# A change to a kernel

A Trainium2 kernel in raw Bass. Each change is traced through the code before it is run; then its result is given, and at the end why.

## The inputs

From the reference program:

~~~python
D_MODEL = 1024
BATCH = 1
SEQ = 256
DEPTH = 2
N_META = 16
CHUNK = 128
D_MIX = D_MODEL
RET_HEADS = 4
RET_DK = 128
RET_DV = 128
RET_WIDTH = RET_HEADS * RET_DV
RET_THETA = 10000.0
DIFF_HEADS = 4
DIFF_D = 64
DIFF_DV = 2 * DIFF_D
DIFF_WIDTH = DIFF_HEADS * DIFF_DV
ROPE_THETA = 500000.0
ROPE_DIMS = DIFF_D // 4
D_FF = 2816
EPS = 1e-6
IN_SIZES = (
    RET_HEADS * RET_DK,
    RET_HEADS * RET_DK,
    RET_WIDTH,
    RET_WIDTH,
    DIFF_HEADS * 2 * DIFF_D,
    DIFF_HEADS * 2 * DIFF_D,
    DIFF_WIDTH,
)
D_IN = sum(IN_SIZES)
DEPTH_2 = 1
GRID_W = 64
CTX_LEN = 256
HEAD_DIM = 64
A_WIDTH = D_MODEL // 4
A_HEADS = A_WIDTH // HEAD_DIM
A_CHUNK = 128
B_WIDTH = D_MODEL // 2
B_HEADS = B_WIDTH // HEAD_DIM
B_KV_HEADS = 2
B_GROUP = B_HEADS // B_KV_HEADS
B_KV_WIDTH = B_KV_HEADS * HEAD_DIM
Q_BLOCK = 128
ROPE_AXIS_DIM = HEAD_DIM // 2
ROPE_BASE = 10000.0
C_WIDTH = D_MODEL // 4
C_HEADS = C_WIDTH // HEAD_DIM
C_CHUNK = 64
MIX_WIDTH = A_WIDTH + B_WIDTH + C_WIDTH
def setup_inputs(seed=0):
    out = dict(first_inputs(seed))
    for name, value in second_inputs(seed + 1).items():
        if name != "x":
            out[name + "_2"] = value
    return out
def setup_inputs(seed=0):
    import zlib
    import numpy as np
    out = dict(_drawn_inputs(seed))
    spreads = {}
    factors = {'ctx_2': 3.681,
     'norm1_w_2': 8.0,
     'b_s_2': 8.0,
     'q_norm_w_2': 8.0,
     'k_norm_w_2': 8.0,
     'hgrn_norm_w_2': 8.0,
     'norm2_w_2': 6.037,
     'b_grp_2': 7.973,
     'b_exp_2': 26.775}
    for name, (base, spread) in spreads.items():
        noise = np.random.default_rng([zlib.crc32(name.encode()), seed]).standard_normal(out[name].shape)
        drawn = base * np.exp(spread * noise) if base else spread * noise
        out[name] = __import__('jax').numpy.asarray(drawn.astype(out[name].dtype))
    for name, factor in factors.items():
        out[name] = (out[name] * factor).astype(out[name].dtype)
    return out
~~~

## The kernel

This version passes the check below. Parts that the changes do not touch are left out, as marked.

~~~python
import math
from contextlib import ExitStack
import numpy as np
import concourse.bass as bass
from concourse import mybir
P = 128
D = 1024
C = D // P
META, SEQ = 16, 256
T = META + SEQ
DEPTH = 2
FF = 2816
F = FF // P
HEADS = 4
TT = [(0, 128), (128, 128), (256, 16)]
EPS = 1e-6
LAMBDA_INIT = [0.8 - 0.6 * math.exp(-0.3 * l) for l in range(DEPTH)]
SLOT = 2048
# ... lines 19 to 27 stand in the diff
ARENA = 20304
# ... lines 29 to 36 stand in the diff
BIG_SLOTS = 6
PAIRS = E // 2
CAP = P // 2
PASSES = 256 // CAP
# ... lines 41 to 43 left out
LEVELS = [64, 32, 16, 8, 4, 2, 1]
VEC = {}
def _columns(table, items):
    at = 0
# ... lines 48 to 56 left out
DEC = sum(T - t for t, _ in TT)
# ... lines 58 to 66 left out
        at, n = CON[name]
# ... lines 68 to 97 left out
        for t0, n in TT:
# ... lines 99 to 116 left out
def build(nc, stream_ffn, stream_in, stream_out, stream_mod, stream_in2, stream_out2, stream_expert,
# ... lines 118 to 120 left out
    with ExitStack() as ctx:
        def sb(name, shape, dt=fp32):
            return ctx.enter_context(nc.sbuf_tensor(name, shape, dt))
        def sem(name):
            return ctx.enter_context(nc.semaphore(name))
        ring = sb("ring", [P, 12 * SLOT])
# ... lines 127 to 131 left out
        small = sb("small", [P, 640])
        ps = ctx.enter_context(nc.psum_tensor("ps", [P, 8, 512], fp32))
        def cut(tensor, at, *shape):
            n = int(np.prod(shape))
            piece = tensor[:, at:at + n]
            if len(shape) == 1:
                return piece
            names = "abcd"[:len(shape)]
            sizes = dict(zip(names[1:], shape[1:]))
            return piece.rearrange(f"p ({' '.join(names)}) -> p {' '.join(names)}", **sizes)
        def layout(tensor, at, items):
            found = {}
            for name, *shape in items:
                found[name] = cut(tensor, at, *shape)
                at += int(np.prod(shape))
            assert at <= tensor.shape[1], (at, tensor.shape)
            return found
        def V(name, *shape):
            at, n = VEC[name]
            return cut(vec, at, *(shape or (n,)))
# ... lines 152 to 154 left out
        def slot(s, *shape):
            return cut(ring, s * SLOT, *shape)
# ... lines 157 to 175 left out
        s_buf, e_buf, a_buf, aT_buf = m["s"], m["e"], m["a"], m["aT"]
# ... lines 177 to 190 left out
        slot_done = sem("slot_done")
# ... lines 192 to 200 left out
        scores_ready, masked_ready, max_ready, exp_ready, attn_ready, attn_turned, attnT_ready = (
# ... lines 202 to 209 left out
        b0 = 2 * C * T
# ... lines 211 to 238 left out
        h2t, xs, ye, selT = m["h2t"], m["xs"], m["ye"], m["selT"]
# ... lines 240 to 245 left out
        R = m
# ... lines 247 to 258 stand in the diff
        proj2_evac, gates_ready, scans_ready, decays_ready, kd_ready, kd_turned, kdT_ready, states_summed, state_ready, qx_ready = (
            sem(x) for x in ("proj2_evac", "gates_ready", "scans_ready", "decays_ready", "kd_ready", "kd_turned", "kdT_ready",
                             "states_summed", "state_ready", "qx_ready"))
        diff_ready, level_exp_ready, level_ready, gram_ready, gram_used = (
            sem(x) for x in ("diff_ready", "level_exp_ready", "level_ready", "gram_ready", "gram_used"))
        o2_ready, o2_sq_ready, o2_sum_ready, o2_std_ready = (sem(x) for x in ("o2_ready", "o2_sq_ready", "o2_sum_ready", "o2_std_ready"))
        v_ss_ready, v_std_ready, v_normed, mlp_mixed = (sem(x) for x in ("v_ss_ready", "v_std_ready", "v_normed", "mlp_mixed"))
        qk_sq_ready, qk_sum_ready, qk_std_ready, qk_normed, qk_swapped, qk_ready = (
            sem(x) for x in ("qk_sq_ready", "qk_sum_ready", "qk_std_ready", "qk_normed", "qk_swapped", "qk_ready"))
# ... lines 268 to 275 left out
        hid_turned, hidT_ready, sel_turned, selT_ready, down_ready, ye_ready, big_done, experts_done, out_ready = (
            sem(x) for x in ("hid_turned", "hidT_ready", "sel_turned", "selT_ready", "down_ready", "ye_ready", "big_done", "experts_done", "out_ready"))
        TAIL = DEPTH * MIX_SLOTS
        N_LEVELS = len(LEVELS) + 2
        UNITS = [(j, hh, i) for j in range(4) for i in range(2) for hh in range(2)]
        ident, ones, half_ones = K("ident"), K("ones"), K("half_ones")
# ... lines 282 to 294 left out
        def _(sp):
# ... lines 296 to 298 left out
            def fill(s, src):
                sp.dma_start(slot(s, SLOT)[:, :src.shape[-1]], src).then_inc(slot_full[s], 16)
            def split_away(n):
                sp.wait_ge(split_ready, 2 * n + 2)
            with sp.Fori(0, DEPTH) as l:
                used = l * MIX_SLOTS
                for i in range(2):
# ... lines 306 to 318 left out
                    for q in range(MIX_SLOTS):
                        if q < NS:
# ... lines 321 to 345 stand in the diff
                    for b in range(BIG_SLOTS):
                        sp.wait_ge(big_done, (pass_ * PAIRS + pair) * BIG_SLOTS + b + 1)
                        sp.dma_start(cut(ring, b * BIG, BIG), stream_expert[pair, b, :, :]).then_inc(big_full[b], 16)
# ... lines 349 to 358 left out
        def _(pe):
# ... lines 360 to 362 left out
            def slot_loaded(s, round_):
                pe.wait_ge(slot_full[s], round_ * 16 + 16)
# ... lines 365 to 373 left out
            def ffn(f, n):
                norm_sum(n, sq)
                with pe.Fori(0, GU_SLOTS // NS) as it:
                    for j in range(NS):
                        if j == 0:
                            pe.wait_ge(xn_ready, f * C + C)
                        pe.wait_ge(gate_up_used, f * F + it * NS + j + 1)
                        for k in range(2):
                            i = 2 * j + k
                            pe.wait_ge(split_ready, f * HALVES + it * PER_ROUND + i + 1 + SPLIT_CREDITS)
                            w = w_split[split_of(i)[0]]
                            for c in range(C):
                                last = product(ps[:, 2 * (j % 4) + k, 0:T], w, c, xn_hi[:, c], xn_lo[:, c], c == 0, c == C - 1)
                            last.then_inc(split_used, 1)
                at = f * HALVES + 2 * GU_SLOTS
                for i in range(F):
                    pe.wait_ge(split_ready, at + i + 1 + SPLIT_CREDITS)
                    pe.wait_ge(hid_split_ready, f * F + i + 1)
                    w = w_split[split_of(i)[0]]
                    hid_at = hid_part(i)
                    if i == 0:
                        pe.wait_ge(gate_up_used, f * F + F + 2)
                    last_pair = 2 * ((NS - 1) % 4)
                    others = [o for o in range(C) if o not in (last_pair, last_pair + 1)]
                    for o in others + [last_pair, last_pair + 1] if i == 0 else range(C):
                        if i == 0 and o == last_pair:
                            pe.wait_ge(gate_up_used, f * F + F + 3)
                        last = product(ps[:, o, 0:T], w, o, xn_hi[:, hid_at], xn_lo[:, hid_at], i == 0, i == F - 1)
# ... lines 402 to 407 stand in the diff
                done = []
                def features(q, tile):
                    slot_loaded(q % NS, round_ + q // NS)
                    w = slot(q % NS, 2, C, P)
# ... lines 412 to 462 left out
                def scores(u):
                    hd, t = divmod(u, 3)
                    t0, nt = TT[t]
                    for g in range(2):
                        rows = slice(64 * g, 64 * g + 64)
                        last = pe.matmul(ps[0:nt, 2 * (u % 2) + g, 0:t0 + nt], rot[rows, hd, t0:t0 + nt],
                                         rot[rows, 4 + hd, 0:t0 + nt], start=True, stop=True)
                    last.then_inc(scores_ready, 1)
# ... lines 471 to 481 stand in the diff
                    pe.wait_ge(attnT_ready, l * 12 + 3 * hd + 3)
                    if hd >= 1:
                        pe.wait_ge(diff_sq_ready, l * 4 + hd)
                    for b, (b0, nb) in enumerate(TT):
# ... lines 486 to 492 left out
                    pe.matmul(ps[:, 7, 0:T], ones, osq, start=True, stop=True).then_inc(diff_sum_ready, 1)
# ... lines 494 to 504 stand in the diff
                pe.wait_ge(masked_ready, l * 12 + 12)
# ... lines 506 to 515 left out
                for hd in range(HEADS):
# ... lines 517 to 528 left out
                    pe.matmul(ps[:, 3, 0:T], ones, o_buf, start=True, stop=True).then_inc(ret_mean_ready, 1)
                    pe.wait_ge(ret_sq_ready, l * 4 + hd + 1)
# ... lines 531 to 537 stand in the diff
                        last = pe.matmul(ps[:, o, 0:T], w[:, c], y[:, c], start=c == 0, stop=c == C - 1)
                    last.then_inc(slot_done, 1)
            with pe.Fori(0, DEPTH) as l:
                ffn(2 * l, 3 * l)
# ... lines 542 to 559 stand in the diff
            pe.wait_ge(x2n_ready, 1)
            job = 0
            def bank():
                nonlocal job
                if job >= 8:
                    pe.wait_ge(proj2_evac, job - 7)
# ... lines 566 to 572 stand in the diff
                    at = i * n if together else 0
                    for c in range(C):
# ... lines 575 to 581 stand in the diff
                    at = t * n % 512
                    for c in range(C):
                        last = pe.matmul(ps[:, b, at:at + n], x2n[:, c, t * P:t * P + P], w[:, c], start=c == 0, stop=c == C - 1)
                last.then_inc(slot_done, 1)
# ... lines 586 to 611 left out
            for n in range(N_LEVELS):
# ... lines 613 to 616 left out
                for d in range(2):
                    for i in range(2):
                        for c in range(2):
                            for hh in range(2):
                                rows = slice(64 * hh, 64 * hh + 64)
# ... lines 622 to 640 left out
            for i in range(2):
                for hh in range(2):
                    rows = slice(64 * hh, 64 * hh + 64)
# ... lines 644 to 673 left out
            def scores2(n):
                j, hh, i = UNITS[n]
                rows = slice(64 * hh, 64 * hh + 64)
# ... lines 677 to 702 left out
                    values2(n - 1)
# ... lines 704 to 710 stand in the diff
            for c in range(C):
# ... lines 712 to 747 left out
            def experts(pass_):
                gather(pass_ * (PAIRS + 1))
                with pe.Fori(0, PAIRS) as pair:
# ... lines 751 to 768 stand in the diff
                    pe.wait_ge(e_hid_ready, n + 1)
                    for f in range(FE // P):
                        last = pe.matmul(ps[:, 4, f * P:f * P + P], e_hid[:, f * P:f * P + P], ident, start=True, stop=True)
                    last.then_inc(hid_turned, 1)
                    pe.wait_ge(sel_gate_ready, n + 1)
                    for t in range(2):
                        last = pe.matmul(ps[:, 5, t * P:t * P + P], sel_gate[:, t], ident, start=True, stop=True)
                    last.then_inc(sel_turned, 1)
# ... lines 777 to 794 stand in the diff
            with pe.If(pe.value_load(most[0:1, 0:1], min_val=0, max_val=SEQ) > CAP):
# ... lines 796 to 799 left out
        def _(act):
# ... lines 801 to 816 left out
            def ffn(f, n, loaded):
                norm(n, sq, std)
                weights_hi(f, 0, 0, loaded)
                for c in range(C):
                    act.wait_ge(xn32_ready, f * C + c + 1)
                    nc.scalar.activation(xn_hi[:, c], xn32[:, c], ACT.Copy).then_inc(xn_hi_ready, 1)
                with act.Fori(0, GU_SLOTS // NS) as it:
                    for j in range(NS):
                        nxt = (j + 1) % NS
                        weights_hi(f, it + (j + 1) // NS, nxt, loaded + it + (j + 1) // NS)
                        act.wait_ge(split_used, f * HALVES + it * PER_ROUND + 2 * j + 1 + USED_CREDITS)
                        nc.scalar.activation(gate_act[:, j % 4], ps[:, 2 * (j % 4), 0:T], ACT.Silu).then_inc(gate_act_ready, 1)
                def hidden_hi(i):
                    act.wait_ge(gate_up_used, f * F + i + 1 + 3)
                    act.wait_ge(split_used, f * HALVES + 2 * GU_SLOTS + max(0, i + 1 - C) + USED_CREDITS)
                    nc.scalar.activation(xn_hi[:, hid_part(i)], hid[:, i], ACT.Copy).then_inc(hid_hi_ready, 1)
                for j in range(DOWN_SLOTS):
                    for k in range(2):
# ... lines 835 to 840 stand in the diff
                    act.wait_ge(slot_done, slots + q + 1)
                    for i in range(tile, tile + 2):
                        if i < 16:
                            if i >= 4:
                                act.wait_ge(rot_ready, l * 16 + i - 3)
                            nc.scalar.activation(raw[:, i % 4], ps[:, i % 4, 0:T], ACT.Copy).then_inc(proj_evac, 1)
# ... lines 847 to 860 left out
                def turned(u):
                    hd, t = divmod(u, 3)
                    t0, nt = TT[t]
                    act.wait_ge(attn_turned, l * 12 + u + 1)
                    if t == 0 and hd >= 2:
# ... lines 866 to 874 stand in the diff
                    if hd >= 1:
                        act.wait_ge(mixed_ready, l * 8 + hd)
                    nc.scalar.activation(o_buf, ps[:, 6, 0:T], ACT.Copy)
                    nc.scalar.activation(osq, ps[:, 6, 0:T], ACT.Square).then_inc(diff_sq_ready, 1)
                    act.wait_ge(diff_sum_ready, l * 4 + hd + 1)
                    nc.scalar.activation(ostd, ps[:, 7, 0:T], ACT.Sqrt, bias=eps, scale=1.0 / P).then_inc(diff_std_ready, 1)
                for u in range(12):
                    nt = TT[u % 3][1]
                    n_keys = TT[u % 3][0] + nt
                    act.wait_ge(max_ready, l * 12 + u + 1)
                    for g in range(2):
                        last = nc.scalar.activation(e_buf[0:nt, u % 2, g, 0:n_keys], s_buf[0:nt, u % 2, g, 0:n_keys], ACT.Exp,
                                                    bias=neg_max[0:nt, u % 2, g:g + 1], accum_out=e_sum[0:nt, u % 2, g:g + 1])
                    last.then_inc(exp_ready, 1)
                    if u >= 1:
# ... lines 890 to 895 stand in the diff
                    act.wait_ge(ret_o_ready, l * 4 + hd + 1)
                    act.wait_ge(mixed_ready, l * 8 + 4 + hd)
                    nc.scalar.activation(o_buf, ps[:, 2, 0:T], ACT.Copy).then_inc(ret_o_evac, 1)
# ... lines 899 to 901 left out
                    nc.scalar.activation(ostd, ps[:, 7, 0:T], ACT.Sqrt, bias=eps, scale=1.0 / P).then_inc(ret_std_ready, 1)
            with act.Fori(0, DEPTH) as l:
                ffn(2 * l, 3 * l, l * ROUNDS)
# ... lines 905 to 910 stand in the diff
                if c >= 4:
# ... lines 912 to 914 left out
            nc.scalar.activation(std2, ps[:, 2, 0:KEYS], ACT.Sqrt, bias=eps, scale=1.0 / D).then_inc(std2_ready, 1)
# ... lines 916 to 922 stand in the diff
            def flat(a):
                return a.rearrange("p a b -> p (a b)")
            evac(0, (z[:, 0], KEYS, ACT.Copy), (z[:, 1], KEYS, ACT.Copy))
            evac(1, (z[:, 2], KEYS, ACT.Copy), (z[:, 3], KEYS, ACT.Copy))
# ... lines 927 to 959 left out
            for i in range(2):
                for hh in range(2):
                    rows = slice(64 * hh, 64 * hh + 64)
# ... lines 963 to 1001 left out
            nc.scalar.activation(h2t.rearrange("p t d -> p (t d)"), ps[:, 4:8, :].rearrange("p b n -> p (b n)"), ACT.Copy).then_inc(h2t_ready, 1)
            def gathered_tokens(n):
                for half in range(2):
                    act.wait_ge(gathered, 2 * n + half + 1)
                    nc.scalar.activation(xs[:, 4 * half:4 * half + 4], ps[:, 6 + half, 0:512].rearrange("p (c s) -> p c s", s=P), ACT.Copy).then_inc(xs_ready, 1)
            def experts(pass_):
# ... lines 1008 to 1014 stand in the diff
                    nc.scalar.activation(hidT, ps[:, 4, 0:FE].rearrange("p (f s) -> p f s", s=P), ACT.Copy).then_inc(hidT_ready, 1)
                    act.wait_ge(sel_turned, n + 1)
                    nc.scalar.activation(selT, ps[:, 5, 0:SEQ], ACT.Copy).then_inc(selT_ready, 1)
                    act.wait_ge(down_ready, n + 1)
                    nc.scalar.activation(ye[:, 0:512], ps[:, 6, 0:512], ACT.Copy).then_inc(ye_ready, 1)
                    act.wait_ge(big_done, n * BIG_SLOTS + 2 * BIG_SLOTS)
                    nc.scalar.activation(ye[:, 512:D], ps[:, 7, 0:512], ACT.Copy).then_inc(ye_ready, 1)
# ... lines 1022 to 1027 left out
        def _(dve):
# ... lines 1029 to 1033 left out
            nc.vector.tensor_reduce(lam_dot, prod, AX.X, ALU.add).then_inc(lam_dots_ready, 1)
            dve.wait_ge(lam_exp_ready, 1)
            for l in range(DEPTH):
                nc.vector.tensor_tensor(neglam[:, l:l + 1], lam_dot[:, 2 * l + 1:2 * l + 2], lam_dot[:, 2 * l:2 * l + 1], ALU.subtract)
                nc.vector.tensor_scalar(sub_w[:, l:l + 1], V("subln")[:, l:l + 1], 1.0 - LAMBDA_INIT[l], None, ALU.mult)
            dve.drain()
# ... lines 1040 to 1045 stand in the diff
            def norm(n, std_from, rstd_to, to, ready):
# ... lines 1047 to 1049 left out
                for c in range(C):
                    nc.vector.scalar_tensor_tensor(to[:, c], h[:, c], V("norms")[:, bass.ds(n * C + c, 1)], rstd_to, ALU.mult, ALU.mult).then_inc(ready, 1)
            def residual(ready, scale):
                for o in range(C):
                    ready(o)
                    nc.vector.scalar_tensor_tensor(h[:, o], ps[:, o, 0:T], scale, h[:, o], ALU.mult, ALU.add).then_inc(h_ready, 1)
# ... lines 1056 to 1060 left out
            def ffn(f, n):
                weights_lo(f, 0, 0)
                norm(n, std, rstd, xn32, xn32_ready)
                for c in range(C):
                    dve.wait_ge(xn_hi_ready, f * C + c + 1)
                    nc.vector.tensor_tensor(xn_lo[:, c], xn32[:, c], xn_hi[:, c].bitcast(fp32), ALU.subtract).then_inc(xn_ready, 1)
                with dve.Fori(0, GU_SLOTS // NS) as it:
                    for j in range(NS):
                        weights_lo(f, it + (j + 1) // NS, (j + 1) % NS)
                        dve.wait_ge(gate_act_ready, f * F + it * NS + j + 1)
                        dve.wait_ge(split_used, f * HALVES + it * PER_ROUND + 2 * j + 2 + USED_CREDITS)
                        to = cut(arena, rest, F * T)[:, bass.ds(it * (NS * T) + j * T, T)]
                        nc.vector.tensor_tensor(to, gate_act[:, j % 4], ps[:, 2 * (j % 4) + 1, 0:T], ALU.mult).then_inc(gate_up_used, 1)
                def hidden_lo(i):
                    dve.wait_ge(hid_hi_ready, f * F + i + 1)
                    at = hid_part(i)
                    nc.vector.tensor_tensor(xn_lo[:, at], hid[:, i], xn_hi[:, at].bitcast(fp32), ALU.subtract).then_inc(hid_split_ready, 1)
                dve.drain()
                for j in range(DOWN_SLOTS):
                    for k in range(2):
                        hidden_lo(2 * j + k)
                    if j + 1 < DOWN_SLOTS:
                        weights_lo(f, 2, j + 1)
                def ready(o):
                    if o < C - 1:
                        dve.wait_ge(y_ready, f * (C - 1) + o + 1)
# ... lines 1087 to 1092 stand in the diff
                    table = "diff" if i < 8 else "ret"
# ... lines 1094 to 1098 left out
                    nc.vector.tensor_tensor(rot[:, i], t_cos[:, i % 2], t_sin[:, i % 2], ALU.add).then_inc(rot_ready, 1)
                def masked(u):
                    t0, nt = TT[u % 3]
# ... lines 1102 to 1111 left out
                def combine(u):
                    t0, nt = TT[u % 3]
# ... lines 1114 to 1122 left out
                    nc.vector.scalar_tensor_tensor(a_buf[0:nt, u % 2, 0:n_keys], e_buf[0:nt, u % 2, 1, 0:n_keys], neg_r[0:nt, u % 2:u % 2 + 1],
                                                   a_buf[0:nt, u % 2, 0:n_keys], ALU.mult, ALU.add).then_inc(attn_ready, 1)
                def diff_norm(hd):
# ... lines 1126 to 1128 left out
                    nc.vector.scalar_tensor_tensor(y[:, 4 + hd], o_buf, sub_w[:, bass.ds(l, 1)], orstd, ALU.mult, ALU.mult).then_inc(mixed_ready, 1)
# ... lines 1130 to 1135 stand in the diff
                combine(11)
                diff_norm(3)
                def decayed(hd):
# ... lines 1139 to 1142 left out
                    wide = DEC - META
# ... lines 1144 to 1146 left out
                for hd in range(HEADS):
# ... lines 1148 to 1150 left out
                    nc.vector.scalar_tensor_tensor(oc, ps[:, 3, 0:T], -1.0 / P, o_buf, ALU.mult, ALU.add).then_inc(ret_centred, 1)
                    dve.wait_ge(ret_std_ready, l * 4 + hd + 1)
                    nc.vector.reciprocal(orstd, ostd)
                    dve.drain()
# ... lines 1155 to 1161 stand in the diff
                ffn(2 * l + 1, 3 * l + 2)
            def wide(a, n, m):
                return a.unsqueeze(2).to_broadcast([P, n, m])
            def flat(a):
                return a.rearrange("p a b -> p (a b)")
            dve.wait_ge(std_ready, 3 * DEPTH + 1)
            nc.vector.reciprocal(rstd, std)
# ... lines 1169 to 1177 stand in the diff
            nc.vector.reciprocal(rstd2, std2)
            dve.drain()
            for c in range(C):
                nc.vector.tensor_tensor(scaled2[:, c % 2], raw2[:, c], rstd2, ALU.mult)
                dve.drain()
                for i in range(2):
                    half = slice(i * SEQ, i * SEQ + SEQ)
# ... lines 1185 to 1200 left out
            dve.wait_ge(decays_ready, 2)
# ... lines 1202 to 1208 stand in the diff
                    dve.wait_ge(gram_ready, n - 1)
                half = LEVELS[n] if n < len(LEVELS) else P
                for d in range(2):
                    b = flat(decay_b[:, 2 * d:2 * d + 2]).rearrange("p (b m) -> p b m", m=2 * half)
                    to = flat(lev[:, n % 2, 2 * d:2 * d + 2]).rearrange("p (b m) -> p b m", m=2 * half)
# ... lines 1214 to 1216 left out
            def level(n):
                dve.wait_ge(level_exp_ready, n + 1)
                half = LEVELS[n] if n < len(LEVELS) else P
                for d in range(2):
                    to = lev[:, n % 2, 2 * d:2 * d + 2].rearrange("p i (b s m) -> p i b s m", s=2, m=half)
# ... lines 1222 to 1294 left out
            def out2(n):
                j, hh, i = UNITS[n]
                rows = slice(64 * hh, 64 * hh + 64)
# ... lines 1298 to 1300 left out
            for n in range(len(UNITS)):
# ... lines 1302 to 1310 left out
                if n >= 1:
# ... lines 1312 to 1318 stand in the diff
            dve.drain()
            for c in range(C):
                nc.vector.scalar_tensor_tensor(h2[:, c], x2[:, c], a2[:, c:c + 1], rstd3, ALU.mult, ALU.mult)
# ... lines 1322 to 1418 left out
def tiles(w, rows, cols):
    lead = w.shape[:-2]
    w = w.reshape(*lead, rows, P, cols, P)
    n = len(lead)
    return w.transpose(*range(n), n + 2, n + 1, n, n + 3)
def by_feature(a):
    return a.reshape(-1, P).T
def lay_out(x, meta_tokens, ffn1_norm, ffn1_w_gate, ffn1_w_up, ffn1_w_down, mix_norm, w_in, ret_gn_w, diff_subln_w,
# ... lines 1427 to 1431 left out
    ffn = np.empty((2 * DEPTH, GU_SLOTS + DOWN_SLOTS, P, SLOT), f)
    for l in range(DEPTH):
        for i, (g, u, d) in enumerate(((ffn1_w_gate, ffn1_w_up, ffn1_w_down), (ffn2_w_gate, ffn2_w_up, ffn2_w_down))):
            to = ffn[2 * l + i]
# ... lines 1436 to 1442 left out
    def rows(w, first, n):
        return w[:, first:first + n].reshape(C, P, n).transpose(1, 0, 2).reshape(P, -1)
    win = np.empty((DEPTH, IN_SLOTS, P, SLOT), f)
    for l in range(DEPTH):
        w = w_in[l]
        q = 0
        for first in (16, 18, 20, 22, "dv", 0, 2, 4, 6, "rv", 12, 14):
            if isinstance(first, str):
                v = rows(w, (24 if first == "dv" else 8) * P, 512)
                win[l, q], win[l, q + 1] = v[:, :SLOT], v[:, SLOT:]
                q += 2
            else:
# ... lines 1455 to 1461 stand in the diff
    twice = np.concatenate([key, key], 2).reshape(D, 256)
    for q, a in enumerate((features(w, 12), features(w, 14), rows(w, 2048, 256), features(w, 10), features(twice, 0),
                           rows(w, 1152, 128), features(w, 4), features(w, 6), features(w, 0), rows(w, 256, 256), features(w, 18))):
        in2[q, :, :a.shape[1]] = a
# ... lines 1466 to 1473 stand in the diff
        at, n = VEC[name]
        vec[:, at:at + n] = np.asarray(a).reshape(-1, n)
    norms = np.stack([np.stack([ffn1_norm[l], mix_norm[l], ffn2_norm[l]]) for l in range(DEPTH)])
# ... lines 1477 to 1509 left out
~~~

## The check

Each version is built for the chip and then run in the instruction-level simulator with its race detector on. The run must end, and the outputs must be finite and agree with the reference within bounds. A version can fail by a data race, a semaphore race, a deadlock, NaN or inf, wrong values, a read of memory that it has not written, or a refusal by the build. The simulator fills memory that was never written with NaN and refuses most reads of bytes that still belong to an earlier tile.

## Change 1, to the kernel above

~~~diff
--- before.py
+++ after.py
@@ -19,9 +19,11 @@
 NS = 11
 GU_SLOTS, DOWN_SLOTS = F, F // 2
 IN_SLOTS, OUT_SLOTS = 14, 8
-LAYER_SLOTS = 2 * (GU_SLOTS + DOWN_SLOTS) + IN_SLOTS + OUT_SLOTS
+MOD_SLOTS, MOD_MIX = 24, 11
+MOD_COLS = SLOT // C
+LAYER_SLOTS = 2 * (GU_SLOTS + DOWN_SLOTS) + IN_SLOTS + MOD_MIX + OUT_SLOTS
 FFN_SLOTS = GU_SLOTS + DOWN_SLOTS
-MIX_SLOTS = IN_SLOTS + OUT_SLOTS
+MIX_SLOTS = IN_SLOTS + MOD_MIX + OUT_SLOTS
 HALF = SLOT // 2
 PER_ROUND = 2 * NS
 HALVES = 2 * FFN_SLOTS
@@ -29,8 +31,9 @@
 SPLITS = 4
 ROUNDS = LAYER_SLOTS // NS
 assert LAYER_SLOTS % NS == 0 and (GU_SLOTS + DOWN_SLOTS) % NS == 0
-MOD_SLOTS, IN2_SLOTS = 24, 11
-TAIL_SLOTS = MOD_SLOTS + IN2_SLOTS + OUT_SLOTS
+IN2_SLOTS = 11
+MOD_TAIL = MOD_SLOTS - DEPTH * MOD_MIX
+TAIL_SLOTS = MOD_TAIL + IN2_SLOTS + OUT_SLOTS
 E, FE = 32, 512
 GROUPS, PER_GROUP = 4, 8
 BIG = 4096
@@ -247,12 +250,15 @@
         most = ctx.enter_context(nc.sbuf_tensor("most", [P, 1], mybir.dt.int32))
         w_r = cut(con, CON["decay"][0], C, GROUPS + E)
         w_sp = cut(vec, VEC["lam"][0], HEADS, P)
-        m = layout(small, 64, [("mod", 48, 2), ("a1", C, 2), ("a2", C), ("cc", C, 2), ("ss", 8), ("vstd", 8), ("vr", 8),
-                               ("amax", 2), ("anm", 2), ("asum", 2), ("arsum", 2)])
+        MOD_AT = 64
+        m = layout(small, MOD_AT, [("mod", 48, 2), ("a1", C, 2), ("a2", C), ("cc", C, 2), ("ss", 8), ("vstd", 8), ("vr", 8),
+                               ("amax", 2), ("anm", 2), ("asum", 2), ("arsum", 2), ("modrow", MOD_COLS)])
+        mod_row = m["modrow"][0:2]
         mod, a1, a2, cc, v_ss, v_std, v_rstd = (m[x] for x in ("mod", "a1", "a2", "cc", "ss", "vstd", "vr"))
         a_max, a_nmax, a_sum, a_rsum = (m[x] for x in ("amax", "anm", "asum", "arsum"))
         SH1, SC1, G1, SH2, SC2, G2 = (slice(C * i, C * i + C) for i in range(6))
         big_full = [sem(f"big_full{b}") for b in range(BIG_SLOTS)]
+        mod_row_ready, mod_turned, mod_ready = sem("mod_row_ready"), sem("mod_turned"), sem("mod_ready")
         ctx_loaded, router_loaded, spatial_loaded = sem("ctx_loaded"), sem("router_loaded"), sem("spatial_loaded")
         cc_ready, x_ready, sq2_ready, sq2_used, std2_ready, x2n_ready = (
             sem(x) for x in ("cc_ready", "x_ready", "sq2_ready", "sq2_used", "std2_ready", "x2n_ready"))
@@ -321,25 +327,30 @@
                             split_away(first + FFN_SLOTS + q)
                         else:
                             sp.wait_ge(slot_done, used + q - NS + 1)
-                        fill(q % NS, stream_in[l, q, :, :] if q < IN_SLOTS else stream_out[l, q - IN_SLOTS, :, :])
+                        if q < IN_SLOTS:
+                            fill(q % NS, stream_in[l, q, :, :])
+                        elif q < IN_SLOTS + MOD_MIX:
+                            fill(q % NS, stream_mod[l * MOD_MIX + (q - IN_SLOTS), :, :])
+                        else:
+                            fill(q % NS, stream_out[l, q - IN_SLOTS - MOD_MIX, :, :])
             def tail_fill(q, src):
                 if q < NS:
                     split_away(2 * DEPTH * FFN_SLOTS + q)
                 else:
                     sp.wait_ge(slot_done, TAIL + q - NS + 1)
                 fill(q % NS, src)
-            for q in range(MOD_SLOTS):
-                tail_fill(q, stream_mod[q, :, :])
-                if q == 2:
+            for q in range(MOD_TAIL):
+                tail_fill(q, stream_mod[DEPTH * MOD_MIX + q, :, :])
+            for q in range(IN2_SLOTS):
+                if q == NS - MOD_TAIL:
                     sp.wait_ge(lam_exp_ready, 1)
                     sp.dma_start(w_sp, w_spatial).then_inc(spatial_loaded, 16)
                     sp.wait_ge(h_ready, 7 * C)
                     sp.dma_start(raw2[:, :, SEQ:KEYS], ctx_in).then_inc(ctx_loaded, 16)
                     sp.dma_start(w_r, w_router).then_inc(router_loaded, 16)
-            for q in range(IN2_SLOTS):
-                tail_fill(MOD_SLOTS + q, stream_in2[q, :, :])
+                tail_fill(MOD_TAIL + q, stream_in2[q, :, :])
             for q in range(OUT_SLOTS):
-                tail_fill(MOD_SLOTS + IN2_SLOTS + q, stream_out2[q, :, :])
+                tail_fill(MOD_TAIL + IN2_SLOTS + q, stream_out2[q, :, :])
             sp.wait_ge(slot_done, TAIL + TAIL_SLOTS)
             def experts(pass_):
                 with sp.Fori(0, PAIRS) as pair:
@@ -402,6 +413,20 @@
                         if i == F - 1 and o < C - 1:
                             last.then_inc(y_ready, 1)
                     last.then_inc(split_used, 1)
+            def mod_rows(at, q, s, loaded):
+                slot_loaded(s, loaded)
+                if at == 0:
+                    pe.wait_ge(cc_ready, 1)
+                pe.wait_ge(mod_ready, q + 1)
+                w = slot(s, C, MOD_COLS)
+                for c in range(C):
+                    last = pe.matmul(ps[0:2, 5, 0:MOD_COLS], cc[:, c], w[:, c], start=c == 0, stop=c == C - 1)
+                last.then_inc(slot_done, 1)
+            def mod_turn(q):
+                pe.wait_ge(mod_row_ready, q + 1)
+                for i in range(2):
+                    last = pe.matmul(ps[:, 5, MOD_COLS + 2 * i:MOD_COLS + 2 * i + 2], mod_row[:, i * P:i * P + P], ident[0:2, 0:2], start=True, stop=True)
+                last.then_inc(mod_turned, 1)
             def mixer(l, n, round_):
                 norm_sum(n, msq)
                 pe.wait_ge(mix_in_ready, l * C + C)
@@ -471,11 +496,11 @@
                 def turn(u):
                     t0, nt = TT[u % 3]
                     pe.wait_ge(attn_ready, l * 12 + u + 1)
-                    if u >= 2:
-                        pe.wait_ge(attnT_ready, l * 12 + u - 1)
+                    if u >= 1:
+                        pe.wait_ge(attnT_ready, l * 12 + u)
                     for b in range(u % 3 + 1):
                         b0, nb = TT[b]
-                        last = pe.matmul(ps[0:nb, 4 + u % 2, b * P:b * P + nt], a_buf[0:nt, u % 2, b0:b0 + nb],
+                        last = pe.matmul(ps[0:nb, 4, b * P:b * P + nt], a_buf[0:nt, u % 2, b0:b0 + nb],
                                          ident[0:nt, 0:nt], start=True, stop=True)
                     last.then_inc(attn_turned, 1)
                 def diff_out(hd):
@@ -494,11 +519,16 @@
                 for u in range(12):
                     scores(u)
                     if u >= 1:
+                        mod_turn(l * MOD_MIX + u - 1)
+                    if u >= 1:
                         turn(u - 1)
                     if u >= 3 and u % 3 == 0:
                         diff_out(u // 3 - 1)
                     if u >= 3 and u % 3 == 1:
                         diff_sum(u // 3 - 1)
+                    if u < MOD_MIX:
+                        q = IN_SLOTS + u
+                        mod_rows(u, l * MOD_MIX + u, q % NS, round_ + q // NS)
                 turn(11)
                 diff_out(3)
                 diff_sum(3)
@@ -531,7 +561,7 @@
                     pe.matmul(ps[:, 7, 0:T], ones, osq, start=True, stop=True).then_inc(ret_var_ready, 1)
                 pe.wait_ge(mixed_ready, l * 8 + 8)
                 for o in range(C):
-                    q = IN_SLOTS + o
+                    q = IN_SLOTS + MOD_MIX + o
                     slot_loaded(q % NS, round_ + q // NS)
                     w = slot(q % NS, C, P)
                     for c in range(C):
@@ -542,18 +572,13 @@
                 mixer(l, 3 * l + 1, l * ROUNDS + 3)
                 ffn(2 * l + 1, 3 * l + 2)
             norm_sum(3 * DEPTH, sq)
-            pe.wait_ge(cc_ready, 1)
             pe.wait_ge(h_ready, 7 * C)
             def tail_slot(q, *shape):
                 slot_loaded(q % NS, DEPTH * ROUNDS + q // NS)
                 return slot(q % NS, *shape)
-            for q in range(MOD_SLOTS):
-                w = tail_slot(q, 2, C, P)
-                for i in range(2):
-                    at = 2 * (2 * q + i)
-                    for c in range(C):
-                        last = pe.matmul(ps[:, 1, at:at + 2], w[:, i, c], cc[:, c], start=c == 0, stop=c == C - 1)
-                last.then_inc(slot_done, 1)
+            for q in range(MOD_TAIL):
+                mod_rows(1, DEPTH * MOD_MIX + q, q, DEPTH * ROUNDS)
+                mod_turn(DEPTH * MOD_MIX + q)
             for c in range(C):
                 pe.wait_ge(sq2_ready, c + 1)
                 pe.matmul(ps[:, 2, 0:KEYS], ones, sq2[:, c % 4], start=c == 0, stop=c == C - 1).then_inc(sq2_used, 1)
@@ -566,7 +591,7 @@
                 job += 1
                 return (job - 1) % 8
             def features(q, n, together):
-                w = tail_slot(MOD_SLOTS + q, 2, C, P)
+                w = tail_slot(MOD_TAIL + q, 2, C, P)
                 for i in range(2):
                     if i == 0 or not together:
                         b = bank()
@@ -575,7 +600,7 @@
                         last = pe.matmul(ps[:, b, at:at + n], w[:, i, c], x2n[:, c, 0:n], start=c == 0, stop=c == C - 1)
                 last.then_inc(slot_done, 1)
             def tokens(q, n, tiles_):
-                w = tail_slot(MOD_SLOTS + q, SLOT)[:, 0:C * n].rearrange("p (c n) -> p c n", c=C)
+                w = tail_slot(MOD_TAIL + q, SLOT)[:, 0:C * n].rearrange("p (c n) -> p c n", c=C)
                 for t in range(tiles_):
                     if t * n % 512 == 0:
                         b = bank()
@@ -704,7 +729,7 @@
             values2(len(UNITS) - 1)
             pe.wait_ge(y2_ready, 2 + len(UNITS))
             for o in range(C):
-                w = tail_slot(MOD_SLOTS + IN2_SLOTS + o, C, P)
+                w = tail_slot(MOD_TAIL + IN2_SLOTS + o, C, P)
                 for c in range(C):
                     last = pe.matmul(ps[:, o, 0:SEQ], w[:, c], y2[:, c], start=c == 0, stop=c == C - 1)
                 last.then_inc(slot_done, 1)
@@ -751,18 +776,19 @@
                     n = pass_ * PAIRS + pair
                     g = pass_ * (PAIRS + 1) + pair
                     pe.wait_ge(xs_ready, 2 * g + 2)
-                    for e in range(2):
-                        rows = slice(CAP * e, CAP * e + CAP)
-                        for part in range(2):
-                            b = 2 * e + part
-                            w = cut(ring, b * BIG, C, FE)
-                            pe.wait_ge(big_full[b], n * 16 + 16)
-                            if e == 0:
-                                pe.wait_ge((hidT_ready, selT_ready)[part], n + 1)
-                            for c in range(C):
-                                last = pe.matmul(ps[rows, 4 + part, 0:FE], xs[:, c, rows], w[:, c], start=c == 0, stop=c == C - 1)
-                            last.then_inc(big_done, 1)
-                        if e == 0:
+                    for part in range(2):
+                        pe.wait_ge((hidT_ready, selT_ready)[part], n + 1)
+                        for e in range(2):
+                            pe.wait_ge(big_full[2 * part + e], n * 16 + 16)
+                        for c in range(C):
+                            for e in range(2):
+                                rows = slice(CAP * e, CAP * e + CAP)
+                                last = pe.matmul(ps[rows, 4 + part, 0:FE], xs[:, c, rows], cut(ring, (2 * part + e) * BIG, C, FE)[:, c],
+                                                 start=c == 0, stop=c == C - 1)
+                                if c == C - 1:
+                                    last.then_inc(big_done, 1)
+                        if part == 0:
+                            pe.wait_ge(selT_ready, n + 1)
                             pe.wait_ge(ye_ready, 2 * n + 2)
                             scatter(False)
                     gather(g + 1)
@@ -777,18 +803,19 @@
                     pe.wait_ge(hidT_ready, n + 2)
                     for half in range(2):
                         pe.wait_ge(xs_ready, 2 * g + 3 + half)
-                        for e in range(2):
-                            rows = slice(CAP * e, CAP * e + CAP)
-                            w = cut(ring, (4 + e) * BIG, FE // P, D)
-                            if half == 0:
+                        if half == 0:
+                            for e in range(2):
                                 pe.wait_ge(big_full[4 + e], n * 16 + 16)
-                            for f in range(FE // P):
+                        for f in range(FE // P):
+                            for e in range(2):
+                                rows = slice(CAP * e, CAP * e + CAP)
+                                w = cut(ring, (4 + e) * BIG, FE // P, D)
                                 last = pe.matmul(ps[rows, 6 + half, 0:512], hidT[:, f, rows], w[:, f, half * 512:half * 512 + 512],
                                                  start=f == 0, stop=f == FE // P - 1)
-                            if half == 1:
-                                last.then_inc(big_done, 1)
-                            elif e == 1:
-                                last.then_inc(down_ready, 1)
+                                if half == 1 and f == FE // P - 1:
+                                    last.then_inc(big_done, 1)
+                        if half == 0:
+                            last.then_inc(down_ready, 1)
                 pe.wait_ge(ye_ready, (pass_ + 1) * PAIRS * 2 + 2)
                 pe.wait_ge(selT_ready, (pass_ + 1) * PAIRS + 1)
             experts(0)
@@ -835,6 +862,9 @@
                         hidden_hi(2 * j + k)
                     if j + 1 < DOWN_SLOTS:
                         weights_hi(f, 2, j + 1, loaded + 2)
+            def mod_evac(slots):
+                act.wait_ge(slot_done, slots)
+                nc.scalar.activation(mod_row, ps[0:2, 5, 0:MOD_COLS], ACT.Copy).then_inc(mod_row_ready, 1)
             def mixer(l, n, slots):
                 norm(n, msq, mstd)
                 def features(q, tile):
@@ -866,9 +896,9 @@
                         act.wait_ge(diff_o_ready, l * 4 + hd - 1)
                     full = min(t + 1, 2)
                     copy = nc.scalar.activation(aT_buf[:, hd % 2, 0:full, t0:t0 + nt],
-                                                ps[:, 4 + u % 2, 0:full * P].rearrange("p (b i) -> p b i", b=full)[:, :, 0:nt], ACT.Copy)
+                                                ps[:, 4, 0:full * P].rearrange("p (b i) -> p b i", b=full)[:, :, 0:nt], ACT.Copy)
                     if t == 2:
-                        copy = nc.scalar.activation(aT_buf[0:META, hd % 2, 2, t0:t0 + nt], ps[0:META, 4 + u % 2, 2 * P:2 * P + nt], ACT.Copy)
+                        copy = nc.scalar.activation(aT_buf[0:META, hd % 2, 2, t0:t0 + nt], ps[0:META, 4, 2 * P:2 * P + nt], ACT.Copy)
                     copy.then_inc(attnT_ready, 1)
                 def diff_evac(hd):
                     act.wait_ge(diff_o_ready, l * 4 + hd + 1)
@@ -890,6 +920,8 @@
                         turned(u - 1)
                     if u >= 3 and u % 3 == 0:
                         diff_evac(u // 3 - 1)
+                    if u < MOD_MIX:
+                        mod_evac(slots + IN_SLOTS + u + 1)
                 turned(11)
                 diff_evac(3)
                 for hd in range(HEADS):
@@ -905,6 +937,8 @@
                 mixer(l, 3 * l + 1, l * MIX_SLOTS)
                 ffn(2 * l + 1, 3 * l + 2, l * ROUNDS + 5)
             norm(3 * DEPTH, sq, std)
+            for q in range(MOD_TAIL):
+                mod_evac(TAIL + q + 1)
             act.wait_ge(ctx_loaded, 16)
             for c in range(C):
                 act.wait_ge(x_ready, c + 1)
@@ -916,7 +950,7 @@
             job = 0
             def evac(q, *copies):
                 nonlocal job
-                act.wait_ge(slot_done, TAIL + MOD_SLOTS + q + 1)
+                act.wait_ge(slot_done, TAIL + MOD_TAIL + q + 1)
                 for to, n, func in copies:
                     nc.scalar.activation(to, ps[:, job % 8, 0:n], func).then_inc(proj2_evac, 1)
                     job += 1
@@ -1008,7 +1042,7 @@
                 gathered_tokens(pass_ * (PAIRS + 1))
                 with act.Fori(0, PAIRS) as pair:
                     n = pass_ * PAIRS + pair
-                    act.wait_ge(big_done, n * BIG_SLOTS + BIG_SLOTS + 3)
+                    act.wait_ge(big_done, n * BIG_SLOTS + BIG_SLOTS + 2)
                     nc.scalar.activation(e_act, ps[:, 4, 0:FE], ACT.Silu).then_inc(e_act_ready, 1)
                     gathered_tokens(pass_ * (PAIRS + 1) + pair + 1)
                     act.wait_ge(hid_turned, n + 1)
@@ -1040,6 +1074,7 @@
             for l in range(DEPTH):
                 nc.vector.tensor_scalar(neglam[:, l:l + 1], neglam[:, l:l + 1], -LAMBDA_INIT[l], None, ALU.add)
             dve.sem_inc(split_ready, SPLIT_CREDITS)
+            dve.sem_inc(mod_ready, 1)
             dve.sem_inc(gate_up_used, 3)
             dve.wait_ge(h_loaded, 16)
             dve.sem_inc(h_ready, C)
@@ -1087,6 +1122,11 @@
                     else:
                         dve.wait_ge(split_used, f * HALVES + HALVES + USED_CREDITS)
                 residual(ready, 0.5)
+            def mod_bias(q):
+                dve.wait_ge(mod_turned, q + 1)
+                to = small[:, bass.ds(MOD_AT + 4 * q, 4)].rearrange("p (o n) -> p o n", n=2)
+                bias = V("b_mod")[:, bass.ds(2 * q, 2)].unsqueeze(2).to_broadcast([P, 2, 2])
+                nc.vector.tensor_tensor(to, ps[:, 5, MOD_COLS:MOD_COLS + 4].rearrange("p (o n) -> p o n", n=2), bias, ALU.add).then_inc(mod_ready, 1)
             def mixer(l, n, slots):
                 norm(n, mstd, mrstd, xn, mix_in_ready)
                 for i in range(16):
@@ -1130,6 +1170,7 @@
                 for u in range(12):
                     masked(u)
                     if u >= 1:
+                        mod_bias(l * MOD_MIX + u - 1)
                         combine(u - 1)
                     if u >= 4 and u % 3 == 1:
                         diff_norm(u // 3 - 1)
@@ -1155,7 +1196,7 @@
                     nc.vector.scalar_tensor_tensor(on, oc, V("gn")[:, bass.ds(l * HEADS + hd, 1)], orstd, ALU.mult, ALU.mult)
                     dve.drain()
                     nc.vector.tensor_tensor(y[:, hd], on, rgate[:, hd], ALU.mult).then_inc(mixed_ready, 1)
-                residual(lambda o: dve.wait_ge(slot_done, slots + IN_SLOTS + o + 1), 1.0)
+                residual(lambda o: dve.wait_ge(slot_done, slots + IN_SLOTS + MOD_MIX + o + 1), 1.0)
             with dve.Fori(0, DEPTH) as l:
                 ffn(2 * l, 3 * l)
                 mixer(l, 3 * l + 1, l * MIX_SLOTS)
@@ -1169,9 +1210,8 @@
             dve.drain()
             for c in range(C):
                 nc.vector.scalar_tensor_tensor(raw2[:, c, 0:SEQ], h[:, c, META:T], V("final")[:, c:c + 1], rstd[:, META:T], ALU.mult, ALU.mult).then_inc(x_ready, 1)
-            dve.wait_ge(slot_done, TAIL + MOD_SLOTS)
-            nc.vector.tensor_tensor(mod, ps[:, 1, 0:96].rearrange("p (o n) -> p o n", n=2), wide(V("b_mod"), 48, 2), ALU.add)
-            dve.drain()
+            for q in range(MOD_TAIL):
+                mod_bias(DEPTH * MOD_MIX + q)
             nc.vector.scalar_tensor_tensor(a1, mod[:, SC1], 1.0, wide(V("norm1"), C, 2), ALU.add, ALU.mult)
             nc.vector.scalar_tensor_tensor(a2, mod[:, SC2, 0], 1.0, V("norm2"), ALU.add, ALU.mult)
             dve.wait_ge(std2_ready, 1)
@@ -1202,7 +1242,7 @@
             for d in range(2):
                 last = nc.vector.tensor_tensor(qx[:, 2 * d:2 * d + 2], qx[:, 2 * d:2 * d + 2], hq, ALU.mult)
             last.then_inc(qx_ready, 1)
-            dve.wait_ge(slot_done, TAIL + MOD_SLOTS + IN2_SLOTS)
+            dve.wait_ge(slot_done, TAIL + MOD_TAIL + IN2_SLOTS)
             nc.vector.memset(S_acc, 0.0)
             def difference(n):
                 if n >= 2:
@@ -1312,7 +1352,7 @@
                     out2(n - 1)
             out2(len(UNITS) - 1)
             for o in range(C):
-                dve.wait_ge(slot_done, TAIL + MOD_SLOTS + IN2_SLOTS + o + 1)
+                dve.wait_ge(slot_done, TAIL + MOD_TAIL + IN2_SLOTS + o + 1)
                 nc.vector.scalar_tensor_tensor(x2[:, o], ps[:, o, 0:SEQ], mod[:, G1, 0][:, o:o + 1], raw2[:, o, 0:SEQ], ALU.mult, ALU.add).then_inc(x2_ready, 1)
             dve.wait_ge(std3_ready, 1)
             nc.vector.reciprocal(rstd3, std3)
@@ -1455,7 +1495,7 @@
                 win[l, q] = features(w, first)
                 q += 1
     wout = np.ascontiguousarray(tiles(w_out, C, C).reshape(DEPTH, OUT_SLOTS, P, D))
-    mod = np.ascontiguousarray(tiles(w_mod_2[0], C, 48).reshape(MOD_SLOTS, 2, P, D).transpose(0, 2, 1, 3).reshape(MOD_SLOTS, P, SLOT))
+    mod = np.stack([rows(w_mod_2[0], q * MOD_COLS, MOD_COLS) for q in range(MOD_SLOTS)])
     w = w_in_2[0]
     in2 = np.zeros((IN2_SLOTS, P, SLOT), f)
     key = w[:, 1024:1152].reshape(D, 2, 1, 64)
@@ -1466,8 +1506,8 @@
     out2 = np.ascontiguousarray(tiles(w_out_2[0], C, C).reshape(OUT_SLOTS, P, D))
     expert = np.empty((PAIRS, BIG_SLOTS, P, BIG), f)
     up = expert[:, 0:4].reshape(PAIRS, 2, 2, P, C, FE)
-    up[:, :, 0] = w1_2[0].reshape(PAIRS, 2, C, P, FE).transpose(0, 1, 3, 2, 4)
-    up[:, :, 1] = w3_2[0].reshape(PAIRS, 2, C, P, FE).transpose(0, 1, 3, 2, 4)
+    up[:, 0] = w1_2[0].reshape(PAIRS, 2, C, P, FE).transpose(0, 1, 3, 2, 4)
+    up[:, 1] = w3_2[0].reshape(PAIRS, 2, C, P, FE).transpose(0, 1, 3, 2, 4)
     expert[:, 4:6] = w2_2[0].reshape(PAIRS, 2, FE // P, P, D).transpose(0, 1, 3, 2, 4).reshape(PAIRS, 2, P, BIG)
     vec = np.empty((P, N_VEC), f)
     def put(name, a):
~~~

### Trace

1. Hunks in order.
 - Constants: MOD_MIX 11, MOD_COLS 256, larger MIX_SLOTS and LAYER_SLOTS, MOD_TAIL.
 - Allocation: `modrow` in `small`; semaphores `mod_row_ready`, `mod_turned`, `mod_ready`.
 - SP: mod slots inside the mixer, shorter tail, ctx/router loads moved.
 - PE: `mod_rows`, `mod_turn` in bank 5; `turn` only in bank 4; out slots shifted; tail slots renumbered; expert loops interleaved.
 - ACT: `mod_evac`, bank 4 in `turned`, tail indices, `big_done` threshold 3 to 2.
 - DVE: `mod_ready` credit, `mod_bias`, residual and tail indices.
 - Host: `mod` and `up` layouts.

2. Slot arithmetic. FFN_SLOTS = 22 + 11 = 33, or three rounds of 11. MIX_SLOTS = 14 + 11 + 8 = 33, also three rounds (formerly 22, two rounds). LAYER_SLOTS = 66 + 33 = 99, ROUNDS = 9 (formerly 8), and the assert holds. Round map for layer l: first FFN 9l+0..2, mixer 9l+3..5, second FFN 9l+6..8. The tail starts at round 18 = `DEPTH * ROUNDS`. TAIL_SLOTS = 2 + 11 + 8 = 21.

3. `small` space. From 64: 96+16+8+16+8+8+8+2+2+2+2 = 168, then 256, ends at 488 of 640. `mod_row` takes partitions 0..1. `mod_bias` writes at MOD_AT + 4q, 4 wide; q=0 gives 64..67, q=23 gives 156..159, exactly the 96 columns of `mod`.

4. Does the host layout agree? `rows(w, 256q, 256)` gives [P, C*256]; PE reads `slot(s, C, MOD_COLS)`, with `cc[:, c]` stationary. The result is 2 rows by 256 features. `mod_turn` transposes both 128-column halves to columns 256..257 and 258..259, and the bias uses `b_mod` at 2q..2q+1. That matches feature tiles 2q, 2q+1.

5. Handshake in bank 5. The credit makes `mod_ready` 1.
 - u=0: `mod_rows` needs mod_ready 1 and raises slot_done; `mod_evac` waits slots+15, then raises mod_row_ready 1.
 - u=1: PE issues scores(1), `mod_turn(0)` waits 1; DVE masks u=1, `mod_bias(0)` waits mod_turned 1 and raises mod_ready to 2; PE `mod_rows(1)` waits 2.
 - u=10: `mod_rows` waits 11, raised by bias 9; bias 10 happens at u=11. In layer 1, q=11 waits 12, which bias 10 supplies.
 - Is `mod_row` overwritten while PE reads it? `mod_evac(u+1)` follows slot_done of `mod_rows(u+1)`, issued after `mod_turn(u)`; the Trainium skill's tensor engine page has MATMULs complete in program order. Closed.

6. Can u iterations deadlock? PE turn(u-1) wants attn_ready from combine(u-1), behind `mod_bias(u-1)`, which needs `mod_turn(u-1)`, issued before turn. ACT `turned(u-1)` precedes `mod_evac(u)`, and in layer 0 `mod_rows(u)` needs only mod_ready u+1, its slot and, at u=0, cc_ready. `turn(u)` in bank 4 waits attnT_ready l*12+u, satisfied by `turned(u-1)`. diff_out at u=3 wants attnT_ready 3, from turned(2), also before evac(3). No cycle.

7. Bank 5 before u=0: its earlier users in the projection are in lines left out, so the ordering of their reads with `mod_rows(0)` is undecided here.

8. Slot rounds on PE. Mixer q=14 sits in slot 3, `round_ + 1`; q=24 in slot 2, `round_ + 2`; out q=25..32 in slots 3..10, `round_ + 2`, with round_ = 9l+3. So the last mixer round is 9l+5. SP refills slot q-11 after slot_done used+q-10, matching PE order. Residual waits slots+25+o+1, right.

9. ACT callers of the rounds. First FFN: loaded = `l * ROUNDS`; fine at 0 and 9. Second: the context line `ffn(2 * l + 1, 3 * l + 2, l * ROUNDS + 5)` stays as it was. Is 5 still right? By step 2 the second FFN's weights arrive in rounds 6..8. The old map was 3 + 2 = 5; the new one is 3 + 3 = 6.

10. Following it: `weights_hi(f, it + (j+1)//NS, nxt, loaded + it + (j+1)//NS)` takes the load round as its last argument; its body is left out and unchanged, so by the passing code's map round r is the value 16r+16 of slot_full. For l=0, slot 0, the wait is for 96. Round 5 had already brought slot_full[0] to 96 for PE's mixer q=22. The weights arrive with the sixth-round fill, at 112. So ACT's wait is already met and it reads ring slot 0 with nothing that orders it after the new DMA.

11. Does another wait order it? ACT's `norm` follows PE's norm sum over h, which follows slot_done of the last out slot, q=32. That orders the old contents' use, and only permits SP's refills. Slot 10 was held by q=32 itself, so its new 1 MiB fill can start only then. PE waits split_ready, raised after the splitting, and gives no order to the fill. `split_used` concerns the split buffers. Nothing ties ACT's read to the DMA. The DMA page of the Trainium skill says only the full increment means the data has landed. At it=1 the wait is one round early again; the same at l=1 (14 against 15). Finding: ring read by ACT while the fill writes it.

12. Experts. The host now gives [pair, part, e], b = 2*part+e, matching PE. big_done rises in order b=0,1 then 2,3; ACT's +2 covers bank 4 of both halves. Interleaved groups use partitions 0..63 and 64..127, different quadrants, so start flags do not clear each other. hidT_ready and selT_ready waits for parts 0 and 1 remain. The down products release slot 4 then 5 and down_ready after e=1. Closed.

13. Tail. PE `mod_rows(1, 22+q, q, 18)`, slot q, round 18, right; ACT waits TAIL+q+1; DVE bias 22, 23 precede a1 and a2. SP's ctx loads come before q=9 of IN2, tail index 11. Same point in the ring's first pass; x2n comes from ctx, and those first eleven fills do not need it.

14. Weighing: the handshake and layouts hold. The stale `+ 5` leaves ACT's ring reads unordered with the DMA in layer 0's second FFN, on every schedule. The race detector should report this. The forecast is a data race on the ring.

Verdict before the run: it fails with a data race (chance of passing: 4 in 100).

### Result

The version deadlocked.

~~~text
DeadlockException: Deadlock detected!
simulate(): machine quiescent with 14 timeline(s) still parked — deadlock:
  Core 0: PE waits for ACT, ACT waits for PE.
  The program has branches, so an instruction said to be still to come may never run.
  Core 0: PE is stuck at I-3072 (Matmult, kernel.py:428): mod_row_ready (Sem164) is 3 and must be >= 4. ACT I-6586 (Activation, kernel.py:867) adds 1 on each pass of its loop, and ACT is stuck in that loop at I-6625; 12 more instructions would add to it.
  Core 0: ACT is stuck at I-6625 (Activation, kernel.py:910): diff_sum_ready (Sem144) is 0 and must be >= 1. PE I-3084 (Matmult, kernel.py:518) would add 1, but comes 6 instructions after I-3072, where PE is stuck; 3 more instructions would add to it.
  Core 0: PL is stuck at I-10138 (EventSemaphore): barrier_Pool_Activation_PE_DVE_SP_gather (Sem96) is 0 and must be >= 4. SP I-10135 (Drain, just after kernel.py:367) would add 1, but comes 170 instructions after I-10225, where SP is stuck; 3 more instructions would add to it.
  Core 0: SP is stuck at I-10225 (FusedRegOps, just before kernel.py:306): slot_done (Sem114) is 18 and must be >= 19. PE I-2632 (Matmult, kernel.py:441) adds 1 on each pass of its loop, and PE is stuck in that loop at I-3072; 53 m
~~~

## Trying a fix

PE waits at `mod_turn` for `mod_row_ready` 4 but has 3. `mod_row_ready` 3 and `slot_done` 18 = 14 + 4 place PE at u=4 of layer 0, in `mod_turn(3)`. ACT, at u=3 in `diff_evac(0)`, wants `diff_sum_ready` 1. `mod_evac(3)` stands behind that wait; PE's `diff_sum(0)` stands behind `mod_turn(3)`. That is the cycle step 6 missed; SP, wanting 19, and PL only follow. The printout is cut. The change's placing of `mod_evac` last sets it off. One cure is for ACT to evacuate before `diff_evac`. Moving only PE's `mod_turn` past `diff_sum` fails: `turn(3)` needs `combine(3)`, behind `mod_bias(3)`, which needs that turn. The same crossing waits at u=6 and u=9. The stale `l * ROUNDS + 5` of steps 9 to 11 needs 6 = 3 + 33 / 11.

~~~diff
--- before.py
+++ after.py
@@ -919,8 +919,8 @@
                     if u >= 1:
                         turned(u - 1)
+                    if u < MOD_MIX:
+                        mod_evac(slots + IN_SLOTS + u + 1)
                     if u >= 3 and u % 3 == 0:
                         diff_evac(u // 3 - 1)
-                    if u < MOD_MIX:
-                        mod_evac(slots + IN_SLOTS + u + 1)
                 turned(11)
                 diff_evac(3)
@@ -936,5 +936,5 @@
                 ffn(2 * l, 3 * l, l * ROUNDS)
                 mixer(l, 3 * l + 1, l * MIX_SLOTS)
-                ffn(2 * l + 1, 3 * l + 2, l * ROUNDS + 5)
+                ffn(2 * l + 1, 3 * l + 2, l * ROUNDS + 6)
             norm(3 * DEPTH, sq, std)
             for q in range(MOD_TAIL):
~~~

At u=3 PE reaches `mod_rows(3)` needing only `turned(2)` and earlier work, so `mod_evac(3)` cannot wait on `diff_evac(0)`; PE then passes `mod_turn(3)` and reaches `diff_sum(0)`. The same holds at u=6 and u=9. Round 6 gives ACT the wait for 112, which SP fills once the out slots are done. No space changes. Risks are unprinted thresholds tied to the old slot or expert order, and bank 5 between projection and `mod_rows(0)`. Chance of passing: 82 in 100.

The patched version passed the check.

The pass confirms that the reordered calls end the deadlock; `+ 6` was never tried alone. The patched version was not run on a chip. It cures the fault; `diff_evac` now waits behind `mod_rows`. One forecast reading needs correction: "once the out slots are done" fits slots 3 to 10; slot 0 held mod slot q=22.

## Why change 1 failed

Each engine's stream meets its waits in order, as the code shows, so an increment must not stand behind a wait that its waiter satisfies only later. Before the change, the printed waits of PE at u=4 ahead of `diff_sum(0)` asked ACT for nothing behind `diff_evac(0)`: `turn(3)` waits for `turned(1)` and for `combine(3)`, which uses the exponentials of u=3, and ACT issues both before `diff_evac(0)`. A chip would hang too (not run); the Trainium skill's page on debugging hangs names unsatisfiable semaphore waits as a cause.

The trace in hindsight. Step 6 went wrong. It answered "No cycle" after noting that "`turned(u-1)` precedes `mod_evac(u)`", and left out the call printed between them, `diff_evac(u // 3 - 1)`. Listing both engines' calls for u=3 and u=4 would have shown the cycle. Step 14's "the handshake and layouts hold" inherits the error.

Steps 9 to 11 found something different: the stale `l * ROUNDS + 5`. The arithmetic holds, and the patched version no longer has that value. How `weights_hi` turns the round into a count stands in lines left out, so the early read is inferred. Its effect is not run, because the deadlock comes in layer 0's mixer, before the second FFN. Step 14's forecast of a data race therefore named a fault that the run never reached. Step 10's "sixth-round fill" is the seventh fill of the slot, that of round 6 counting from 0; its 112 is right. Step 13's "Same point in the ring's first pass" is false too: the ctx and router loads stood after the fill of tail index 2, and now stand after that of index 10. That move plays no part in this deadlock.

To carry over. When a new cross-engine handshake is threaded through a software-pipelined loop, write out every call of both engines for the trips where conditional calls fire. Check that no increment the peer needs sits behind a wait which the peer satisfies only later, itself or through a third engine.
